# A change to a kernel

A Trainium2 kernel in raw Bass. Each change is traced through the code before it is run; then its result is given, and at the end why.

## The inputs

From the reference program:

~~~python
D_MODEL = 1024
BATCH = 1
SEQ = 512
DEPTH = 2
N_A = DEPTH // 2
N_B = DEPTH - N_A
PLE_DIM = 256
N_HEADS = 16
HEAD_DIM = 64
ROPE_DIM = 32
QK_DIM = HEAD_DIM + ROPE_DIM
Q_LORA = 384
KV_LORA = 256
MIX_WIDTH = N_HEADS * HEAD_DIM
MLA_IN = Q_LORA + KV_LORA + ROPE_DIM + MIX_WIDTH
SB_IN = 2 * MIX_WIDTH
ROPE_THETA = 10000.0
Q_BLOCK = 128
EPS = 1e-6
N_A_LAYERS = DEPTH // 2
N_B_LAYERS = DEPTH - N_A_LAYERS
CHUNK = 128
A_EXPAND = 2
A_WIDTH = A_EXPAND * D_MODEL
A_GROUPS = 16
A_GROUP_DIM = A_WIDTH // A_GROUPS
N_Q_HEADS = D_MODEL // HEAD_DIM
N_KV_HEADS = max(1, N_Q_HEADS // 8)
Q_PER_KV = N_Q_HEADS // N_KV_HEADS
B_WIDTH = N_Q_HEADS * HEAD_DIM
KV_WIDTH = N_KV_HEADS * HEAD_DIM
WINDOW = 128
EPS_2 = 1e-5
_drawn_inputs = setup_inputs
def setup_inputs(seed=0):
    out = dict(first_inputs(seed))
    for name, value in second_inputs(seed + 1).items():
        if name != "x":
            out[name + "_2"] = value
    return out
def setup_inputs(seed=0):
    import zlib
    import numpy as np
    out = dict(_drawn_inputs(seed))
    spreads = {}
    factors = {'mla_ln_g': 8.0,
     'mla_q_norm_g': 8.0,
     'mla_kv_norm_g': 8.0,
     'mla_q_head_g': 8.0,
     'mla_k_head_g': 8.0,
     'kv_ln_g': 8.0,
     'sb_ln_g': 8.0,
     'a_norm_g_2': 8.0,
     'a_ln_g_2': 31.36,
     'a_ln_b_2': 28.855,
     'a_bs_2': 8.0,
     'kv_norm_g_2': 23.258,
     'b_kv_2': 19.404,
     'b_norm_g_2': 21.512,
     'b_bq_2': 8.0,
     'b_sinks_2': 182.264,
     'final_norm_g_2': 20.359}
    for name, (base, spread) in spreads.items():
        noise = np.random.default_rng([zlib.crc32(name.encode()), seed]).standard_normal(out[name].shape)
        drawn = base * np.exp(spread * noise) if base else spread * noise
        out[name] = __import__('jax').numpy.asarray(drawn.astype(out[name].dtype))
    for name, factor in factors.items():
        out[name] = (out[name] * factor).astype(out[name].dtype)
    return out
~~~

## The kernel

This version passes the check below. Parts that the changes do not touch are left out, as marked.

~~~python
import numpy as np
from contextlib import ExitStack
import concourse.bass as bass
from concourse import mybir
F32 = mybir.dt.float32
F32R = mybir.dt.float32r
I32 = mybir.dt.int32
ALU = mybir.AluOpType
ACT = mybir.ActivationFunctionType
AX = mybir.AxisListType
P = 128
T = 512
MB = T // P
D = 1024
KD = D // P
# ... lines 16 to 33 left out
def constants():
# ... lines 35 to 42 left out
    parts = {
        "ident": np.eye(P),
# ... lines 45 to 85 left out
def build(nc, ctx, ins, out, cols):
    sems = {}
    def S(name):
        if name not in sems:
            sems[name] = ctx.enter_context(nc.semaphore(name))
        return sems[name]
# ... lines 92 to 99 left out
    xT = keep("xT", [P, KD, T])
    a0h, a0l = keep("a0h", [P, KD, T], F32R), keep("a0l", [P, KD, T], F32R)
# ... lines 102 to 105 left out
    sg = keep("sg", [P, KD, T])
# ... lines 107 to 114 left out
    ident, keep_t, inv_mla = (cst[:, slice(*cols[n])] for n in ("ident", "keep_t", "inv_mla"))
# ... lines 116 to 135 left out
    a1h, a1l = put("a1h", [P, KD, T], 0, F32R), put("a1l", [P, KD, T], 16, F32R)
# ... lines 137 to 141 left out
    pe_out = put("pe_out", [P, KD, T], 32)
# ... lines 143 to 158 left out
    kT_sh = put("kT_sh", [P, KD, T], 32)
    v_sh = put("v_sh", [P, MB, D], 48)
    qT_sb = put("qT_sb", [P, KD, T], 64)
# ... lines 162 to 221 left out
    A0 = [(a0h[:, k, :], a0l[:, k, :]) for k in range(KD)]
    A1 = [(a1h[:, k, :], a1l[:, k, :]) for k in range(KD)]
# ... lines 224 to 284 left out
    def result_bank(m, half):
        return ps[4 * ((lin["b_out"].group0 + half) % 2) + m]
# ... lines 287 to 332 left out
    def _(pe):
# ... lines 334 to 407 left out
        pe.transpose(ps[7][:, 0:64], gains_row[:, :], ident[0:64, 0:64])
        pe.transpose(ps[7][:, 64:64 + MB], pos_f[:, :], ident[0:MB, 0:MB]).then_inc(S("gains_T"), 1)
        for m in range(MB):
            pe.wait_ge(S(f"x_in{m}"), 16)
            for k in range(KD):
                if m == 0 and k == 7:
                    pe.wait_ge(S("gains_ok"), 2)
                t = pe.transpose(ps[k][:, m * P:(m + 1) * P], x_tok[:, m, k * P:(k + 1) * P], ident)
# ... lines 416 to 420 left out
        def latents(first, last):
            def do():
                G = lin["q_up"].group0
                pe.wait_ge(S(group_read[G - 2][0]), group_read[G - 2][1])
                for k in range(first, last):
                    if k == 4:
                        pe.wait_ge(S("src_ready"), 1)
                    for m in range(MB):
                        t = pe.transpose(ps[lat_bank(k)][:, m * P:(m + 1) * P], proj[:, m, k * P:(k + 1) * P], ident)
# ... lines 430 to 434 left out
        def to_T(s, ring, sem, bank=7):
            for m in range(MB):
                t = pe.transpose(ps[bank][0:QK, m * P:(m + 1) * P], ring[s][:, m, :], ident)
# ... lines 438 to 456 left out
        def mla_probs_T(h, first):
# ... lines 458 to 460 left out
            for n, q in enumerate(reversed(range(MB))):
                pe.wait_ge(S("p_ready"), MB * h + (n + 1))
                for j in range(q + 1):
                    b, c = KEY_BANK[j]
                    t = pe.transpose(ps[3 + b][:, c + (q - j) * P:c + (q - j + 1) * P],
                                     pr[:, QRY_COL[q] + j * P:QRY_COL[q] + (j + 1) * P], ident)
# ... lines 467 to 507 left out
        def on_the_way(l):
            assert lin[f"out{l}"].group0 % 2 == 0
            def extra_inputs():
                pe.wait_ge(S("p_in"), 16 * (l + 1))
                for k in range(2):
                    for m in range(MB):
                        t = pe.transpose(ps[4 + k][:, m * P:(m + 1) * P], p_tok[:, m, k * P:(k + 1) * P], ident)
                    t.then_inc(S("p_T"), 1)
            def spatial_weights():
# ... lines 517 to 519 left out
                for g in range(GROUPS):
                    t = pe.transpose(ps[4 + g // 4][:, (g % 4) * P:(g % 4 + 1) * P], ws_tok[:, g, :], ident)
# ... lines 522 to 625 left out
        def keys_and_q():
            pe.wait_ge(S(group_read[G][0]), group_read[G][1])
            pe.wait_ge(S("kv_dup"), 4)
            for e in range(2):
                for m in range(MB):
                    t = pe.transpose(ps[W_SCORES[1] + e][:, m * P:(m + 1) * P], k_dup[:, m, e, :], ident)
                t.then_inc(S("k2_T"), 1)
            win_q(0, W_SCORES[0] + 1)
        def first_scores():
            pe.wait_ge(S("k2_ok"), 2)
            pe.wait_ge(S("bqT_ok"), 1)
            win_scores(0, 0, 0)
        def win_scores(h, s, e):
            rows = slice(HD * s, HD * s + HD)
            for n in range(MB):
                bank, c = ps[W_SCORES[s] + n // 2], (n % 2) * 256
                q = bqT[rows, n * P:(n + 1) * P]
                if n == 0:
                    pe.matmul(bank[:, P:2 * P], q, k2T[rows, e, 0:P], start=True, stop=False, skip_group_check=True)
                    pe.matmul(bank[:, P:2 * P], ident_r[:, :], window_r[:, P:2 * P], start=False, stop=True, skip_group_check=True)
                else:
                    pe.matmul(bank[:, c:c + 256], q, k2T[rows, e, (n - 1) * P:(n + 1) * P], start=n == 2, stop=False, skip_group_check=True)
                    t = pe.matmul(bank[:, c:c + 256], ident_r[:, :], window_r[:, :], start=False, stop=True, skip_group_check=True)
            t.then_inc(S("w_done"), 1)
        def win_probs_T(s):
            for j in range(MB):
                bank, c = ps[W_PROBS + j // 2], (j % 2) * 256
                t = pe.transpose(bank[:, c:c + P], pw[s][:, j, P:2 * P], ident)
                if j < MB - 1:
                    t = pe.transpose(bank[:, c + P:c + 2 * P], pw[s][:, j + 1, 0:P], ident)
            t.then_inc(S("wT_done"), 1)
        def win_values(h, s, e, first=False):
            pe.wait_ge(S("pwT_ok"), h + 1)
            if not first:
                pe.wait_ge(S("ow_read"), h)
            for j in range(MB):
                n = min(256, T - j * P)
                t = pe.matmul(ps[W_OUT][:, j * P:j * P + n], v_dup[:, e, j, :], pwT[s][:, j, 0:n],
                              start=j == 0, stop=j == MB - 1, skip_group_check=True)
            t.then_inc(S("ow_done"), 1)
        def win_q(i, bank=W_Q):
            pe.wait_ge(S("bq_ok"), i + 1)
            if not (isinstance(i, int) and i == 0):
                pe.wait_ge(S("bqT_ok"), i)
            for m in range(MB):
                t = pe.transpose(ps[bank][:, m * P:(m + 1) * P], bqr[:, m, :], ident)
            t.then_inc(S("bqT_done"), 1)
        def win_step(h, s, i, before, after, q=True):
            if after is not None:
                if s == 0:
                    pe.wait_ge(S("bqT_ok"), i + 2)
                pe.wait_ge(S("wexp_done"), h + 1)
                win_scores(h + 2, s, after)
                if s == 1 and q:
                    win_q(i + 2)
            if before is not None:
                win_values(h - 1, 1 - s, before, first=isinstance(h, int) and h == 1)
            if before is None:
                pe.wait_ge(S(read), n)
            pe.wait_ge(S("pw_ok"), h + 1)
            win_probs_T(s)
        linear("b_gate", late={4: keys_and_q, 6: first_scores})
        win_scores(1, 1, 0)
        read, n = group_read[G + 1]
        pe.wait_ge(S(read), n - 3)
        win_q(1, W_PROBS)
        win_step(0, 0, 0, None, 0)
        win_step(1, 1, 0, 0, 0)
        with pe.Fori(1, 3) as i:
            for s in range(2):
                win_step(2 * i + s, s, i, 0, 0)
        for i in range(3, PAIRS):
            for s in range(2):
                win_step(2 * i + s, s, i, (2 * i + s - 1) // 8, 1 if i < PAIRS - 1 else None, q=i < PAIRS - 2)
        pe.wait_ge(S("wexp_done"), HEADS)
        linear("b_out", before={1: lambda: win_values(HEADS - 1, 1, 1)})
        for k in range(KD):
            pe.wait_ge(S("fin_ready"), k + 1)
            if k % 4 == 0:
                G = lin["b_out"].group0 + k // 4
                pe.wait_ge(S(group_read[G][0]), group_read[G][1])
            if k == 5:
                for n, (sem, count, t) in enumerate((("acc_done", 7 * 4 + 6, acc), ("sq_done", 8 * 4 + 8, sq[1]))):
                    pe.wait_ge(S(sem), count)
                    for m in range(MB):
# ... lines 711 to 718 stand in the diff
    def _(act):
        link = Chain(act, S("act_chain"))
        ahead = [0]
        def split_to(r, i=None):
            while ahead[0] <= r:
                split(ahead[0], i)
                ahead[0] += 1
        def split(r, i=None):
            if r >= len(loads):
                return
            L, k0, nk, c0, w = loads[r]
            turn = 0 if i is None else i
            act.wait_ge(loaded[r % 4], 16 * (r // 4 + 1) + turn * 32)
            if r >= 2:
                act.wait_ge(S("ring_used"), r - 1 + turn * 8)
            act.activation(w_hi[r % 2][:, 0:nk, 0:w], stage[r % 4][:, 0:nk, 0:w], ACT.Copy).then_inc(S("hi_ready"), 1)
        def hi(s):
            src, h, _ = parts(s)
            name, k = item(s)
            if name in ROUND:
                act.wait_ge(S("x_new"), 8 * ROUND[name] + k + 1)
                act.activation(h, xT[:, k, :], ACT.Identity, scale=gain(name, k)).then_inc(S("act_hi"), 1)
            else:
                act.wait_ge(S("src_ready"), source(s))
                act.activation(h, src, ACT.Copy).then_inc(S("act_hi"), 1)
        def used(name):
            act.wait_ge(S("ring_used"), end_load(name))
        def group_done(L, g, i=None):
            act.wait_ge(S("ring_used"), L.load0 + (g + 1) * L.lpg + (0 if i is None else i * 2 * L.lpg))
        def linear(name, read=None, extra=(), first=None, further=False, near=False):
            L, extra = lin[name], list(extra)
            def reads(g, banks, i=None):
                if read:
                    if L.load0 + (g + 1) * L.lpg < len(loads):
                        group_done(L, g, i)
                    for n in banks:
                        read(L, g if i is None else g + 2 * i, n, ps[4 * ((L.group0 + g) % 2) + n])
            def groups(count, i=None):
                for g in range(count):
                    for j in range(L.lpg):
                        split_to(L.load0 + g * L.lpg + j + 1, i)
                        if g and j < 2:
                            reads(g - 1, range(4) if L.lpg == 1 else range(2 * j, 2 * j + 2), i)
                        if extra:
                            extra.pop(0)()
                end = L.load0 + count * L.lpg
                split_to(end + (0 if near else 1), i)
                if first:
                    first()
                reads(count - 1, range(2), i)
                if further:
                    split_to(end + 2, i)
                reads(count - 1, range(2, 4), i)
            if name in LOOPED:
                n = 3 if further else 1 if near else 2
                split_to(L.load0 + n - 1)
                assert ahead[0] == L.load0 + n
                with act.Fori(0, L.n // 2) as i:
                    ahead[0] = L.load0 + n
                    groups(2, i)
                ahead[0] = end_load(name) + n
            else:
                groups(L.n)
            assert not extra
        def square(r, k):
            act.wait_ge(S("x_new"), 8 * r + k + 1)
            if k >= 2 or r:
                act.wait_ge(S("acc_done"), 7 * r + (max(1, k - 2) if k >= 2 else 0))
            act.activation(sq[k % 2][:, :], xT[:, k, :], ACT.Square).then_inc(S("sq_done"), 1)
        def chunk(t, k):
            return t[:, k, :] if isinstance(k, int) else t[:, bass.ds(k, 1), :]
        def silu_gate(L, g, n, bank):
            k = 4 * g + n
            act.wait_ge(S(L.read), k + 1)
            act.activation(sg[:, k, :], sg[:, k, :], ACT.Silu).then_inc(S("sg_ready"), 1)
        def copy_to(t):
            def read(L, g, n, bank):
                act.activation(chunk(t, 4 * g + n), bank[:, :], ACT.Copy).then_inc(S(L.read), 1)
            return read
        def normed_rows(t, r):
            def read(L, g, n, bank):
                if g == 0 and n == 0:
# ... lines 801 to 807 left out
        for k in range(KD):
# ... lines 809 to 814 left out
        def the_masks():
# ... lines 816 to 821 left out
            act.activation(ident_r[:, :], ident, ACT.Copy).then_inc(S("masks_ok"), 1)
# ... lines 823 to 862 left out
        def head_T(h, s, sem, to, g, ok, bank=7):
# ... lines 864 to 932 left out
        def rest_of_layer(l, r, after):
# ... lines 934 to 936 left out
            hi(first_item[after] + KD - 1)
            square(r, KD - 1)
# ... lines 939 to 1039 left out
        def x_square(r, after=None):
            def read(L, g, n, bank):
# ... lines 1042 to 1045 left out
                if not after:
                    act.activation(sg[:, k, :], xT[:, k, :], ACT.Identity, scale=gain("final", k)).then_inc(S("fin_ready"), 1)
# ... lines 1048 to 1100 left out
        for h in range(2):
            act.wait_ge(S("fin_T"), 4 * h + 4)
            for m in range(2):
                act.activation(out_tok[:, m, h * T:(h + 1) * T], result_bank(m, h)[:, :], ACT.Identity, scale=nrm[:, m:m + 1])\
                   .then_inc(S("out_act"), 1)
    @block.vector
    def _(dve):
# ... lines 1108 to 1180 left out
        def mean_square(r, eps, sums):
            dve.wait_ge(S("norm_done"), r + 1)
            dve.tensor_scalar(nrm, sums, 1.0 / D, eps, ALU.mult, ALU.add).then_inc(S("nrm_in"), 1)
            dve.wait_ge(S("nrm_ok"), r + 1)
        def norm(r, eps, name):
            def do():
                bank = ps[4 * ((lin[name].group0 + 1) % 2) + 3]
                mean_square(r, eps, bank[:, 0:MB])
                for m in range(MB):
                    t = dve.tensor_scalar(sq[0][:, m * P:(m + 1) * P], ident, nrm[:, m:m + 1], None, ALU.mult)
# ... lines 1191 to 1228 left out
        for k in range(KD):
# ... lines 1230 to 1284 left out
        linear("mla_gate", normed_to(sg, 0), [nothing, latent_mean] + [nothing] * 4
# ... lines 1286 to 1332 left out
        def o_gate(h, s, pair, bank, done, read, name):
# ... lines 1334 to 1336 left out
            g = sg[rows, pair, :] if isinstance(pair, int) else sg[rows, bass.ds(pair, 1), :]
# ... lines 1338 to 1391 left out
        def rest_of_layer(l, r, after, meanwhile=nothing):
            linear(f"out{l}", add_out(l), [nothing, lambda: stream(f"p{l}", 0, 2, extra_input(l)), nothing, meanwhile])
            for k in range(3, KD):
# ... lines 1395 to 1397 left out
            lo(first_item[after] + KD - 1)
            add_square(r, KD - 1)
# ... lines 1400 to 1407 left out
        linear("sb_gate", normed_to(sg, 1))
# ... lines 1409 to 1465 left out
        def two_gated(g, n):
            ks = [4 * g + n, 4 * g + n + 1]
            for s, k in enumerate(ks):
                dve.wait_ge(S("gs_ready"), k + 1)
                dve.tensor_tensor(chunk(ug, k), chunk(ug, k), sgm[s][:, :], ALU.mult).then_inc(S("sgm_free"), 1)
            for s, k in enumerate(ks):
                dve.wait_ge(S("sgm_free"), k + 3)
                dve.wait_ge(S("act_lo"), k + (first_item["y"] - 1))
                dve.tensor_tensor(tmp[s][:, :], chunk(ug, k), v_g[:, k, :, :] if isinstance(k, int) else v_g[:, bass.ds(k, 1), :, :],
                                  ALU.mult).then_inc(S("src_ready"), 1)
            for s, k in enumerate(ks):
                dve.wait_ge(S("act_hi"), k + (first_item["y"] + 1))
                dve.tensor_tensor(chunk(yl, k), tmp[s][:, :], chunk(yh, k), ALU.subtract).then_inc(S("act_lo"), 1)
        linear("g_u", normed_to(ug, 2), [v_moments] + [v_normed(m) for m in range(MB)], near=True)
        dve.wait_ge(S("bs_in"), 16)
        with dve.Fori(0, GROUPS // 4) as i:
            for s in range(4):
                g = 4 * i + s
                dve.wait_ge(S("sv_free"), g + 5)
                bias = bs_all[:, bass.ds(g, 1), :].to_broadcast([P, MB, P])
                dve.tensor_tensor(v_g[:, bass.ds(g, 1), :, :], ps[4 + s][:, :].rearrange("p (c t) -> p c t", c=MB), bias, ALU.add)\
                   .then_inc(S("sv_read"), 1)
        dve.wait_ge(S("sv_read"), 4 + GROUPS)
        linear("g_g", normed_to(sgm, 2), then=two_gated, further=True)
        def add_x(r, after=None):
            def read(L, g, n, bank):
                k = 4 * g + n
                if not after and g:
                    dve.wait_ge(S("bank_done"), n + 1)
                dve.tensor_tensor(xT[:, k, :], xT[:, k, :], bank[:, :], ALU.add).then_inc(S("x_new"), 1)
                if after and k:
                    lo(first_item[after] + k - 1)
                if k:
                    add_square(r, k - 1)
            return read
        linear("g_out", add_x(3, "h_bq"), further=True)
        lo(first_item["h_bq"] + KD - 1)
        add_square(3, KD - 1)
        dve.wait_ge(S("rows2_in"), 32)
        linear("b_q", normed_rows(bq_tok, bq_all), [nothing, nothing, norm(3, 1e-5, "b_q")] + [lo_two("h_bkv", t) for t in range(4)])
        linear("b_kv", normed_rows(bkv_tok, bkv_all))
        def win_maxima(h, s):
            dve.wait_ge(S("w_done"), h + 1)
            dve.tensor_reduce(mx[:, 0:1], ps[W_SCORES[s]][:, P:256], AX.X, ALU.max)
            dve.tensor_reduce(mx[:, 1:2], ps[W_SCORES[s]][:, 256:512], AX.X, ALU.max)
            link(dve.tensor_reduce(mx[:, 2:4], ps[W_SCORES[s] + 1][:, :].rearrange("p (n c) -> p n c", n=2), AX.X, ALU.max))
            link(dve.tensor_scalar(nb_w[s], mx, (sink[:, h:h + 1] if isinstance(h, int) else sink[:, bass.ds(h, 1)]), -1.0, ALU.max, ALU.mult))
            dve.tensor_scalar(es_w[s], nb_w[s], (sink[:, h:h + 1] if isinstance(h, int) else sink[:, bass.ds(h, 1)]), None, ALU.add).then_inc(S("wnb_done"), 1)
        def win_normalize(h, s):
            dve.wait_ge(S("wexp_done"), h + 1)
            link(dve.tensor_tensor(ssum_w[s], ssum_w[s], es_w[s], ALU.add))
            link(dve.reciprocal(ssum_w[s], ssum_w[s]))
            for n in range(MB):
                a = P if n == 0 else 0
                t = dve.tensor_scalar(pw[s][:, n, a:256], pw[s][:, n, a:256], ssum_w[s][:, n:n + 1], None, ALU.mult)
            t.then_inc(S("pw_ok"), 1)
        def win_pair(i, first=False, last=False):
            a, b = 2 * i, 2 * i + 1
            win_normalize(a, 0)
            if not last:
                win_maxima(a + 2, 0)
            if not first:
                o_gate(a - 1, 1, i - 1, ps[W_OUT], "ow_done", "ow_read", "o_b")
            win_normalize(b, 1)
            if not last:
                win_maxima(b + 2, 1)
            if first:
                dve.wait_ge(S("sg_ready"), 24)
            o_gate(a, 0, i, ps[W_OUT], "ow_done", "ow_read", "o_b")
        dve.wait_ge(S("sink_in"), 16)
        linear("b_gate", normed_to(sg, 3), [nothing] * 7 + [lambda: win_maxima(0, 0)], near=True)
        win_maxima(1, 1)
        win_pair(0, first=True)
        with dve.Fori(1, PAIRS - 1) as i:
            link.begin(i, 1, 8)
            win_pair(i)
        link.end(PAIRS - 2)
        win_pair(PAIRS - 1, last=True)
        split_to(lin["b_out"].load0 + 1)
        o_gate(HEADS - 1, 1, PAIRS - 1, ps[W_OUT], "ow_done", "ow_read", "o_b")
        linear("b_out", add_x(4))
        mean_square(4, 1e-5, result_bank(3, 1)[:, T - MB:T])
        for h in range(2):
            dve.wait_ge(S("fin_T"), 4 * h + 4)
            for m in (2, 3):
                dve.tensor_scalar(out_tok[:, m, h * T:(h + 1) * T], result_bank(m, h)[:, :], nrm[:, m:m + 1], None, ALU.mult)\
                   .then_inc(S("out_dve"), 1)
    @block.gpsimd
    def _(pool):
        link = Chain(pool, S("pool_chain"))
        def root(ap, n, given, count, ready):
            if given:
                pool.wait_ge(S(given), count)
            return pool.tensor_tensor(ap, ap, minus_half[:, 0:n], ALU.pow).then_inc(S(ready), 1)
        for w, name in enumerate(("mla_q_head_g", "mla_k_head_g")):
            pool.dma_start(head_g[:, w, :], ins[name][0].partition_broadcast(P)).then_inc(S("head_in"), 16)
        def extra_input(l):
            pool.dma_start(p_tok[:, :, :], ins["p"][l, 0].rearrange("(m p) c -> p m c", p=P)).then_inc(S("p_in"), 16)
        for k in range(1, KD):
            pool.wait_ge(S("sq_done"), k + 1)
            if k > 1:
                pool.wait_ge(S("acc_done"), k - 1)
            pool.tensor_tensor(acc[:, :], sq[0][:, :] if k == 1 else acc[:, :], sq[k % 2][:, :], ALU.add).then_inc(S("acc_done"), 1)
        pool.wait_ge(S("half_set"), 1)
        root(nrm, MB, "nrm_in", 1, "nrm_ok")
        def chunk(t, k):
            return t[:, k, :] if isinstance(k, int) else t[:, bass.ds(k, 1), :]
        def rotate(to, src, w, s, add_sem):
            pool.tensor_tensor(to, src, rope[:, w, :, :], ALU.mult)
            pool.tensor_tensor(rope_b[s][:, :, 0:16], src[:, :, 16:32], rope[:, w + 1, :, 0:16], ALU.mult)
            link(pool.tensor_tensor(rope_b[s][:, :, 16:32], src[:, :, 0:16], rope[:, w + 1, :, 16:32], ALU.mult))
            pool.tensor_tensor(to, to, rope_b[s][:, :, :], ALU.add).then_inc(S(add_sem), 1)
        pool.wait_ge(S("tables_ok"), 1)
        pool.wait_ge(S("mla_cq_read"), 8)
        rotate(rope[:, 4, :, :], proj[:, :, Q_LORA + KV_LORA:672], 2, 0, "kr_ok")
        extra_input(0)
        root(lat_ss, 2 * MB, "lat_in", 1, "lat_ok")
        def head_root(ss, name, g):
            root(ss[:, 4 * g:4 * g + 4, :].rearrange("p h m -> p (h m)"), 4 * MB, name + "_in", g + 1, name + "_ok")
        for g in range(4):
            head_root(q_ss, "q_ss", g)
        head_root(k_ss, "k_ss", 0)
        pool.wait_ge(S("kr_ok"), 1)
        pool.wait_ge(S("k_ss_ok"), 1)
        def mla_head(h, s, first=False):
            if not first:
                pool.wait_ge(S("kT_done"), h - 1)
            one = isinstance(h, int)
            q = q_tok[:, :, h * QK:(h + 1) * QK] if one else q_tok[:, :, bass.ds(h * QK, QK)]
            k = kv_tok[:, :, h, 0:HD] if one else kv_tok[:, :, bass.ds(h, 1), 0:HD]
            r = k_ss[:, h, :] if one else k_ss[:, bass.ds(h, 1), :]
            r = r.rearrange("p (m o) -> p m o", o=1) if one else r.rearrange("p o m -> p m o")
            pool.tensor_copy(q_ring[s][:, :, 0:HD], q[:, :, 0:HD])
            rotate(q_ring[s][:, :, HD:QK], q[:, :, HD:QK], 0, s, "qk_ring")
            pool.tensor_tensor(k_ring[s][:, :, 0:HD], k, r.to_broadcast([P, MB, HD]), ALU.mult)
            pool.tensor_tensor(k_ring[s][:, :, HD:QK], rope[:, 4, :, :], r.to_broadcast([P, MB, ROPE]), ALU.mult)\
                .then_inc(S("qk_ring"), 1)
        for s in range(2):
            mla_head(s, s, first=True)
        head_root(k_ss, "k_ss", 1)
        for s in range(2):
            mla_head(2 + s, s)
        for g in range(2, 4):
            head_root(k_ss, "k_ss", g)
        pool.wait_ge(S("k_ss_ok"), 4)
        with pool.Fori(2, PAIRS) as i:
            link.begin(i, 2, 2)
            for s in range(2):
                mla_head(2 * i + s, s)
        link.end(PAIRS - 2)
        root(nrm, MB, "nrm_in", 2, "nrm_ok")
        pool.wait_ge(S("x_new"), 16)
        def kq_parts(pair, s, kq):
            kb, qb, ql = kq[0][s], kq[1][s], kq[2]
            def of_pair(t, cs=slice(0, T)):
                return t[head_rows(s), pair, cs] if isinstance(pair, int) else t[head_rows(s), bass.ds(pair, 1), cs]
            for t, h in ((kT_sh, kb), (qT_sb, qb)):
                last = pool.tensor_copy(h[head_rows(s), :], of_pair(t))
            link(last)
            for t, h, l in ((kT_sh, kb, kb[head_rows(s, True), :]), (qT_sb, qb, ql[head_rows(s), :])):
                for c in (T // 2, 0):
                    cs = slice(c, c + T // 2)
                    last = pool.tensor_tensor(l[:, cs], of_pair(t, cs), h[head_rows(s), cs], ALU.subtract)
            last.then_inc(S("kq_ok"), 1)
        pool.wait_ge(S("sh_k_read"), 8)
        pool.wait_ge(S("sb_q_read"), 4)
        for s in range(2):
            kq_parts(0, s, KQ0)
# ... lines 1634 to 1650 left out
        root(nrm, MB, "nrm_in", 3, "nrm_ok")
# ... lines 1652 to 1670 left out
        root(nrm, MB, "nrm_in", 4, "nrm_ok")
# ... lines 1672 to 1711 left out
        root(nrm, MB, "nrm_in", 5, "nrm_ok")
# ... lines 1713 to 1733 left out
~~~

## The check

Each version is built for the chip and then run in the instruction-level simulator with its race detector on. The run must end, and the outputs must be finite and agree with the reference within bounds. A version can fail by a data race, a semaphore race, a deadlock, NaN or inf, wrong values, a read of memory that it has not written, or a refusal by the build. The simulator fills memory that was never written with NaN and refuses most reads of bytes that still belong to an earlier tile.

## Change 1, to the kernel above

~~~diff
--- before.py
+++ after.py
@@ -711,8 +711,9 @@
                         last = pe.matmul(result_bank(3, 1)[:, T - MB + m:T - MB + m + 1], t[:, m * P:(m + 1) * P], ones[:, 0:1],
                                          start=n == m == 0, stop=n == 1, skip_group_check=True)
                 last.then_inc(S("norm_done"), 1)
-                pe.wait_ge(S("nrm_in"), 5)
             for m in range(MB):
+                if k == KD - 1 and m == MB - 1:
+                    pe.wait_ge(S("nrm_in"), 5)
                 t = pe.transpose(result_bank(m, k // 4)[:, (k % 4) * P:(k % 4 + 1) * P], sg[:, k, m * P:(m + 1) * P], ident)
             t.then_inc(S("fin_T"), 1)
     @block.scalar
~~~

### Trace

1. The diff has one hunk, in the PE's final loop over `k`.
 - Removed: `pe.wait_ge(S("nrm_in"), 5)` directly after the `norm_done` increment, inside `if k == 5`.
 - Added: the same wait inside `for m in range(MB)`, under `k == KD - 1 and m == MB - 1`, so at k=7, m=3.
 - Touched: the position of a wait on `nrm_in`, and through it the PE writes to `result_bank(m, 1)` at k=5, 6 and 7. No shape, index, buffer or increment changes.

2. Bank numbers. `result_bank(m, half)` is `ps[4 * ((group0 + half) % 2) + m]`. Call the four banks of half 1 X0..X3, and those of half 0 Y0..Y3; the sets are disjoint. At k=5 the column sums go to `result_bank(3, 1)[:, T - MB + m:T - MB + m + 1]`, so X3 columns 508 to 511. The last matmul raises `norm_done`.

3. The reader. DVE runs `mean_square(4, 1e-5, result_bank(3, 1)[:, T - MB:T])`. It does `dve.wait_ge(S("norm_done"), r + 1)`, here 5, then `dve.tensor_scalar(nrm, sums, ...)`, which reads X3 columns 508 to 511 and raises `nrm_in` on completion. The value 5 therefore means that the read has ended.

4. Are the sums overwritten before they are read? The transposes write columns `(k % 4) * P` onward.
 - k=4: columns 0:128 of X0..X3, before the sums are made; the change does not affect it.
 - k=5: columns 128:256. k=6: columns 256:384.
 - k=7: columns 384:512; m=3 covers 508 to 511.
 The new wait stands just before that last write, so no byte of the sums is lost. A transpose may clear `has_written` bits of X3, but the Trainium skill's PSUM page says that clears bits and not data, and both sum groups are finished by then. The value suspicion closes on `if k == KD - 1 and m == MB - 1`.

5. Deadlock? DVE's read needs only `norm_done` at 5, raised at k=5, and DVE's preceding work on `b_out`. It does not need k=7's transposes: DVE's wait on `fin_T` comes after `mean_square`. So `nrm_in` reaches 5 without the PE passing the new wait, and no cycle forms.

6. Do the earlier transposes share a bank with the read? After `last.then_inc(S("norm_done"), 1)` the PE issues, with no wait between:
 - m=0: X0[:, 128:256]; m=1: X1[:, 128:256]; m=2: X2[:, 128:256];
 - m=3: X3[:, 128:256].
 The fourth writes the bank that DVE's `tensor_scalar` reads. Both span all 128 partitions, so all four quadrants are shared.

7. Does anything else order that pair? `fin_ready` for k=5 was waited for before the sums, so it says nothing about a read that starts after them. The `group_read` wait occurs only at `k % 4 == 0`, so at k=4, also before. The next wait on the PE is `fin_ready` at 7, for k=6, after the k=5, m=3 write has been issued. In the other direction, DVE waits for `norm_done` only, which precedes the write. DVE's read and the PE's write both follow `norm_done` and are otherwise unordered. The removed line was what closed this: it held k=5's transposes until `nrm_in` was 5.

8. Does the disjointness of columns save it? The PSUM page states that a TensorE write and a VectorE read in one bank and quadrant at the same time raise `PSUM_COLLISION`, also at disjoint columns, and that the guard must be by bank and quadrant rather than by address. The k=6, m=3 write to X3[:, 256:384] has the same exposure unless `fin_ready` at 7 happens to be late; its increment stands in ACT's `x_square`, partly left out. The k=5 write is enough alone. The three transposes at m=0..2 delay it only by time, which is no order.

9. Remaining places. `fin_T` is raised in the same order by the PE alone, once per k; ACT and DVE wait for 4 and 8, and 8 still follows the `nrm_in` wait. At `fin_T` 4 the readers take Y banks while the PE writes X banks, so those do not meet. `nrm` itself is written by DVE and Pool under `nrm_in` and `nrm_ok`, untouched. Operands of the transposes are unchanged and legal.

10. Weighing. By byte addresses the new position is exact, and values would come out right. By bank, the k=5, m=3 transpose and DVE's read of the sums in X3 have no order on any schedule. The remaining doubt is whether the race detector treats the whole bank as one conflict unit; the check's build and simulation would pass if it compared bytes only. The forecast is a PSUM bank conflict between the PE and DVE on `result_bank(3, 1)`.

Verdict before the run: it fails with a data race (chance of passing: 23 in 100).

### Result

The version failed with a data race.

~~~text
PsumBankConflict: PSUM bank conflict (core 0): DVE READ(ps3) and the earlier PE WRITE(ps3) both use PSUM bank 3, partitions 0-31, and nothing orders them: the earlier instruction is PE instruction #6070 and engine DVE is only synchronized with PE instructions through #6062.
Prior Instruction I-6771 :  PE Matmult out=[dt.float32@ps3_set+256:[[512, 128], [1, 128]]] in=[dt.float32@cst_69_set:[[272, 128], [1, 128]], dt.float32@sg_60_set+3456:[[4096, 128], [1, 128]]] start_tensor_calc=True stop_tensor_calc=True is_transpose=True tile_size=(128, 128) tile_position=(0, 0)  update:S[fin_T]++1
Current Instruction I-10910 : DVE TensorScalarPtr wait:S[norm_done]>=5 out=[dt.float32@small_82_set+292:[[640, 128], [1, 4]]] in=[dt.float32@ps3_set+508:[[512, 128], [1, 4]], 0.0009765625, 0.00001] op0=AluOpType.mult reverse0=False op1=AluOpType.add reverse1=False apply_transpose=False is_tensor_scalar_addr=False is_scalar_tensor_tensor=False is_tensor_tensor_scan=False negate_second_output=False  update:S[nrm_in]++1
~~~

## Trying a fix

Steps 6 to 8 found this fault. The PE WRITE(ps3), #6070, at ps3+256 from sg+3456 (6 * 512 + 384), is the k=6, m=3 transpose of step 8; #6062 is the last sum matmul. The wait must precede the first transpose into that bank, k=5, m=3.

~~~diff
--- before.py
+++ after.py
@@ -713,5 +713,5 @@
                 last.then_inc(S("norm_done"), 1)
             for m in range(MB):
-                if k == KD - 1 and m == MB - 1:
+                if k == 5 and m == MB - 1:
                     pe.wait_ge(S("nrm_in"), 5)
                 t = pe.transpose(result_bank(m, k // 4)[:, (k % 4) * P:(k % 4 + 1) * P], sg[:, k, m * P:(m + 1) * P], ident)
~~~

The wait now precedes every transpose into ps3 after the sums, at k=5, 6 and 7. The three transposes at k=5, m=0 to 2 still run before it, in ps0 to ps2, whose earlier reads the group_read wait at k=4 covers. DVE needs only norm_done at 5, so no deadlock forms. No count or space changes; the small remaining risk is a conflict elsewhere that the first one hid. Chance of passing: 95 in 100.

The patched version passed the check.

The pass confirms that a wait before k=5, m=3 satisfies the check; the patched version was not run on a chip. It cures the fault: no write to ps3 stands between the sums and the wait. The three transposes at k=5, m=0 to 2 stay ahead of the wait. Given up is the overlap of the six at k=6 and k=7, m=0 to 2. "the first transpose into that bank": k=4, m=3 came earlier; k=5 is first after the sums. That `group_read` "covers" earlier reads rests on left-out lines.

## Why change 1 failed

A PE write and a DVE read of one PSUM bank and quadrant need an order even at disjoint columns; this is the rule of the Trainium skill's PSUM page. Before the change, the `nrm_in` wait after the `norm_done` increment gave it to every later write. A chip can be harmed: an overlap raises `PSUM_COLLISION` and mostly gives the reader wrong data. No chip run is shown.

The trace in hindsight. Steps 6 to 8 decided it: m=3 writes the bank that DVE reads, and nothing but the moved wait ordered the two.

Step 8 is false where it says that k=6 is exposed "unless `fin_ready` at 7 happens to be late". Lateness is not an order, and the message reports this k=6 write as unordered. The increment of `fin_ready` stands in ACT's `x_square`, which is partly left out, but the finding did not rest on it. The trace put k=5 first; the message names only k=6, though by the code k=5 lacks the same order. The patched version puts its wait before both.

The doubt in step 10, whether the checker compares banks or bytes, is settled: it compares banks.

To carry over. When a wait that protects a PSUM read is moved later, list every access to that bank by another engine than the reader between the old and the new place, and require an order for each one that shares a quadrant with the read, even where its columns differ.
